# A change to a kernel

A Trainium2 kernel in raw Bass. Each change is traced through the code before it is run; then its result is given, and at the end why.

## The inputs

From the reference program:

~~~python
D_MODEL = 1024
BATCH = 1
SEQ = 256
DEPTH = 2
CHUNK = 64
Q_BLOCK = 128
NORM_EPS = 1e-6
POOL_WIDTH = D_MODEL // 4
POOL_GROUPS = 4
POOL_GROUP_DIM = POOL_WIDTH // POOL_GROUPS
POOL_WINDOWS = (2, 4, 8, 16)
CONV_WIDTH = D_MODEL // 4
CONV_K = 3
SGU_WIDTH = D_MODEL // 4
SGU_GROUPS = 4
SGU_GROUP_DIM = SGU_WIDTH // SGU_GROUPS
SGU_SEG = 128
DIFF_HEADS = 4
DIFF_QK_DIM = 64
DIFF_V_DIM = 2 * DIFF_QK_DIM
ATTN_WIDTH = DIFF_HEADS * DIFF_V_DIM
REL_BUCKETS = 32
REL_MAX_DIST = 128
N_SOFTMAX_MAPS = 2 * DIFF_HEADS
N_BRANCH = 4
D_FF = 2816
N_EXPERTS = 8
TOP_K = 2
D_FF_EXPERT = 3584
N_DENSE = (DEPTH + 1) // 2
N_MOE = DEPTH // 2
OFF_POOL = 0
OFF_CONV = OFF_POOL + POOL_WIDTH
OFF_SGU = OFF_CONV + 3 * CONV_WIDTH
OFF_ATTN = OFF_SGU + 2 * SGU_WIDTH
OFF_GATE = OFF_ATTN + 3 * ATTN_WIDTH
IN_COLS = OFF_GATE + N_BRANCH * D_MODEL
N_MEM = 256
GROUP_WIDTH = 512
D_MIX = 4 * GROUP_WIDTH
RET_HEADS = 4
RET_HEAD_DIM = 128
RET_CHUNK = 128
ROPE_BASE = 10000.0
SSD_HEADS = 8
def setup_inputs(seed=0):
    out = dict(first_inputs(seed))
    for name, value in second_inputs(seed + 1).items():
        if name != "x":
            out[name + "_2"] = value
    return out
def setup_inputs(seed=0):
    import zlib
    import numpy as np
    out = dict(_drawn_inputs(seed))
    spreads = {}
    factors = {'sgu_ln_g': 3.755,
     'k_norm_g': 2.695,
     'post_norm_g_2': 3.976,
     'conv_b_2': 3.446,
     'd_skip_2': 8.0,
     'ssd_norm_g_2': 5.257,
     'mem_norm_g_2': 8.0}
    for name, (base, spread) in spreads.items():
        noise = np.random.default_rng([zlib.crc32(name.encode()), seed]).standard_normal(out[name].shape)
        drawn = base * np.exp(spread * noise) if base else spread * noise
        out[name] = jnp.asarray(drawn.astype(out[name].dtype))
    for name, factor in factors.items():
        out[name] = (out[name] * factor).astype(out[name].dtype)
    return out
~~~

## The kernel

This version passes the check below. Parts that the changes do not touch are left out, as marked.

~~~python
import math
from contextlib import ExitStack
import numpy as np
import concourse.bass as bass
from concourse import mybir
F32 = mybir.dt.float32
U32 = mybir.dt.uint32
I32 = mybir.dt.int32
ALU = mybir.AluOpType
ACT = mybir.ActivationFunctionType
AX = mybir.AxisListType
P = 128
# ... lines 13 to 15 left out
LAYERS = 2
EPS = 1e-6
WIDE = 512
# ... lines 19 to 25 left out
D_FF, EXPERTS, D_EXP = 2816, 8, 3584
FF_PAIRS = [(j * WIDE, min(WIDE, D_FF - j * WIDE)) for j in range(-(-D_FF // WIDE))]
EX_PAIRS = D_EXP // WIDE
# ... lines 29 to 32 left out
SSD_H, SSD_P = 8, 64
CONV2 = 4
OFF2 = {"RQ": 0, "RK": 512, "RV": 1024, "RG": 1536, "X0": 2048, "X1": 2560, "Z": 3072, "DT": 3584,
        "SQ": 3592, "SK": 4104, "SV": 4616, "SG": 5128, "MQ": 5640, "MG": 6152}
FIRST_LOADS = 25
# ... lines 38 to 43 stand in the diff
def common_constants():
    i = np.arange(P)
    t, s = i[:, None], i[None, :]
    parts = [t == s, t + s == P - 1, t <= s, t < s, t >= s, np.ones((P, P)), np.broadcast_to(s, (P, P))]
    return np.concatenate([np.asarray(x, np.float32) for x in parts], axis=1)
# ... lines 49 to 79 left out
    for h in range(4):
        lg = math.log(1.0 - 2.0 ** (-5.0 - h))
        parts.append(cut(lambda k, q, lg=lg: np.where(k <= q, np.exp((q - k) * lg), 0.0) * HD ** -0.5))
    return np.concatenate([np.asarray(x, np.float32) for x in parts], axis=1)
# ... lines 84 to 90 stand in the diff
                s = (s + 1) % self.n
            order.append(s)
            if name[:2] in kept or name[0] in kept:
                held.add(s)
            s = (s + 1) % self.n
        self.next = s
        seen = [0] * self.n
        for name, s in zip(names, order):
            assert name not in self.place, name
# ... lines 100 to 110 stand in the diff
    w = [("Q", l), ("K", l), ("V", l), ("UV", l), ("A", l), ("C", l), ("BR1", l)]
    w += [("G", l, 0, 0), ("G", l, 0, 1), ("G", l, 1, 0), ("G", l, 1, 1), ("BR2", l), ("G", l, 2, 0), ("G", l, 2, 1)]
    w += [("BR3", l), ("G", l, 3, 0), ("G", l, 3, 1), ("WO", l, 0), ("WO", l, 1)]
    if l == 0:
        for j in range(len(FF_PAIRS)):
            w += [("FG", j), ("FU", j)]
        w += [("FD", k) for k in range(-(-FF_CH // 4))]
    return w
def expert_tiles(r):
    w = []
    for j in range(EX_PAIRS):
        w += [("EG", r, j), ("EU", r, j)]
    return w + [("ED", r, k) for k in range(EX_CH // 4)]
def norm_jobs(*tag):
    return [("X", *tag, b, hf) for b in range(TB) for hf in range(2)]
UNITS = [(qb, h) for qb in range(TB) for h in range(HEADS)]
# ... lines 127 to 129 left out
        for kind, lag in (("L", 0), ("AT", 1), ("PV", 2)):
# ... lines 131 to 135 left out
def first_jobs(l):
    j = norm_jobs("1", l) + ([("VEC",)] if l == 0 else []) + [("SW", l)]
    for n in ("Q", "K"):
        j += [(n, l, b) for b in range(TB)]
    j += [("QT", l, b) for b in range(TB)]
    j += [("V", l, b) for b in range(TB)]
    j += [("KT", l, b) for b in range(TB)]
    j += [("U", l), ("SV", l)]
    if l == 0:
        j += [("FLIP", m) for m in range(HEADS)]
    j += [("A", l), ("BG", l), ("PM", l), ("CG", l), ("HN", l), ("PY", l), ("SG", l)]
    for i in range(4):
        for n in range(2):
            j += [("G", l, i, n, b) for b in range(TB)]
            j += [(kind, l, u) for kind, u in attention_step(2 * i + n)]
            if i < 3:
                j += [("M", l, i, n, b) for b in range(TB)]
    j += [("M", l, 3, n, b) for n in range(2) for b in range(TB)]
    j += norm_jobs("M", l)
    j += [("WO", l, n, b) for n in range(2) for b in range(TB)]
    j += norm_jobs("2", l)
    return j
def ffn_jobs():
    j = []
    for p in range(len(FF_PAIRS)):
        j += [("FG", p, b) for b in range(TB)]
        if p:
            j += [("FT", p - 1, b) for b in range(TB)]
        j += [("FU", p, b) for b in range(TB)]
    j += [("FD", n, b) for n in range(2) for b in range(TB)]
    j += [("FT", len(FF_PAIRS) - 1, b) for b in range(TB)]
    return j
def expert_jobs(r):
    j = [("EG", r, 0)] + [("SC", r, b, n) for b in range(TB) for n in range(2)] + [("EU", r, 0), ("ST", r)]
    for p in range(1, EX_PAIRS):
        j += [("EG", r, p), ("ET", r, p - 1), ("EU", r, p)]
    j += [("Y", r, 0), ("Y", r, 1), ("ET", r, EX_PAIRS - 1), ("GX", r, 0), ("GX", r, 1)]
    return j
SECOND_TILES = ["MK", "MV", "X0", "X1", "Z", "DT", "MQ", "MG", "SQ", "SK", "SV", "SG", "RQ", "RK", "RV", "RG",
                "O1", "O3", "O2", "O0"]
SECOND_JOBS = (
    "MK0 MK1 MV0 MV1 P00 P01 P10 P11 XB0 XB1 XB2 XB3 Z0 Z1 DT MQ0 MQ1 XT0 XT1 CB0 CB1 AC MG0 MG1 "
    "LM0 LM1 AR0 SQ0 SQ1 AM0 AM1 LM2 LM3 PY0 AR1 SK0 SK1 PM0 PM1 AM2 AM3 PY1 AR2 SV0 SV1 "
# ... lines 179 to 202 stand in the diff
        def sb(name, shape, dt=F32):
            return ctx.enter_context(nc.sbuf_tensor(name, shape, dt))
        def sem(name):
            return ctx.enter_context(nc.semaphore(name))
        ring = sb("ring", [P, NSLOT, TILE])
# ... lines 208 to 226 left out
        def shaped(v, *shape):
# ... lines 228 to 230 left out
            return v.rearrange(f"p ({' '.join(names)}) -> p {' '.join(names)}",
                               **{k: s for k, s in zip(names[1:], shape[1:])})
# ... lines 233 to 239 left out
        A = Views()
# ... lines 241 to 243 left out
        pool_wd = A(LAYERS, 2, P)
        sgu_w = A(LAYERS, 4, P)
        sgu_b = A(LAYERS, 2, P)
        ln_row = A(LAYERS, 256)
        small = A(LAYERS, 32)
        lam_row = A(LAYERS, 4, QK)
        router = A(KC, EXPERTS)
# ... lines 251 to 293 left out
        C = Views()
        mask_strict, mask_incl = C(TRI), C(TRI)
        rope_c, rope_s = C(TB, P), C(TB, P)
        decay = C(4, TRI)
        par_all = C(LAYERS, 80)
        par = C(96)
        post_row = C(D)
        ssd_row = C(512)
        memT = C(KC, SEQ)
        kmT = C(4, SEQ)
        qmT = C(4, SEQ)
        vm = C(TB, 512)
        gm = C(TB, 512)
        xbc = C(8, SEQ + 4)
        xz = C(2 * TB, 512)
        xh, zs = xz[:, 0:TB, :], xz[:, TB:2 * TB, :]
        q2T = C(4, SEQ)
        k2T = C(4, SEQ)
        v2 = C(TB, 512)
        g2 = C(TB, 512)
        yT = C(16, SEQ)
        w1 = C(4, TRI)
        tmpd = C(TB, P)
        small2 = C(256)
# ... lines 318 to 329 left out
        bank = [ctx.enter_context(nc.psum_tensor(f"bank{k}", [P, WIDE], F32)) for k in range(NBANK)]
        bias_dram = nc.dram_tensor("bias_by_distance", [MAPS, REL], F32, kind="Internal")
        tile_full = [sem(f"tile_full{k}") for k in range(NSLOT)]
        tile_free = [sem(f"tile_free{k}") for k in range(NSLOT)]
        bank_full = [sem(f"bank_full{k}") for k in range(NBANK)]
        bank_free = [sem(f"bank_free{k}") for k in range(NBANK)]
        f_tile_full = [sem(f"f_tile_full{k}") for k in range(NSLOT)]
        f_tile_free = [sem(f"f_tile_free{k}") for k in range(NSLOT)]
        f_bank_full = [sem(f"f_bank_full{k}") for k in range(NBANK)]
        f_bank_free = [sem(f"f_bank_free{k}") for k in range(NBANK)]
        x_in, common_in, first_in, zeroed = sem("x_in"), sem("common_in"), sem("first_in"), sem("zeroed")
        vec_ready, vec_out, brev_in = sem("vec_ready"), sem("vec_out"), sem("brev_in")
        norm_r, norm_x = sem("norm_r"), sem("norm_x")
        lam_dot, lam_exp, lam_done = sem("lam_dot"), sem("lam_exp"), sem("lam_done")
        qk_sq, qk_ss, qk_r, qk_n = sem("qk_sq"), sem("qk_ss"), sem("qk_r"), sem("qk_n")
        sgu_t, sgu_var, sgu_r, sgu_n = sem("sgu_t"), sem("sgu_var"), sem("sgu_r"), sem("sgu_n")
        yb_ready, yc_ready = sem("yb_ready"), sem("yc_ready")
        att_max, att_p, att_mix = sem("att_max"), sem("att_p"), sem("att_mix")
        o_sqd, o_ss, o_r, o_n = sem("o_sqd"), sem("o_ss"), sem("o_r"), sem("o_n")
# ... lines 349 to 354 stand in the diff
                                                               sem("dt_ln"), sem("da_ready"), sem("na_ready"))
        a_exp = sem("a_exp")
        mm_max, mm_p = sem("mm_max"), sem("mm_p")
        seg_ready, seg_exp, seg_w = sem("seg_ready"), sem("seg_exp"), sem("seg_w")
        ssd_y, ssd_sq, ssd_n = sem("ssd_y"), sem("ssd_sq"), sem("ssd_n")
        sb_abs, sb_ln, sb_sp, sb_d, sb_w = sem("sb_abs"), sem("sb_ln"), sem("sb_sp"), sem("sb_d"), sem("sb_w")
        ret_q, ret_w, ret_var, ret_r, ret_y = sem("ret_q"), sem("ret_w"), sem("ret_var"), sem("ret_r"), sem("ret_y")
        post_sq, post_done = sem("post_sq"), sem("post_done")
        dve_step, act_step, pool_step = sem("dve_step"), sem("act_step"), sem("pool_step")
# ... lines 364 to 371 stand in the diff
        def fr(job):
            r, s = (banks_f, f_bank_free) if job in banks_f.place else (banks, bank_free)
            return s[r.slot(job)], 1
        def out_of(job):
            r = banks_f if job in banks_f.place else banks
            return bank[r.slot(job)]
        def at(i, per, n):
            return n if i is None else i * per + n
        class Steps:
            def __init__(self, eng, s):
                self.eng, self.s, self.n, self.i, self.per = eng, s, 0, None, 0
            def link(self, ins):
                ins.then_inc(self.s, 1)
                self.n += 1
                self.eng.wait_ge(self.s, self.n if self.i is None else self.n + self.i * self.per)
            def loop(self, i, per):
                self.i, self.per, self.start = i, per, self.n
            def end(self, trips):
                assert self.n - self.start == self.per, (self.n - self.start, self.per)
                self.n, self.i = self.start + trips * self.per, None
        def tile_view(name, k, n):
            r = tiles_f if name in tiles_f.place else tiles
            return ring[:, r.slot(name), 0:k * n].rearrange("p (k n) -> p k n", n=n)
# ... lines 395 to 397 left out
        def sources(name, e=None):
            kind, w_in = name[0], t["w_in"]
            if kind in ("Q", "K", "V", "UV", "A", "C", "G"):
                l = name[1]
                off = {"Q": OFF_ATTN, "K": OFF_ATTN + ATTN, "V": OFF_ATTN + 2 * ATTN, "UV": OFF_SGU, "A": 0,
                       "C": OFF_CONV + 256}.get(kind)
                if kind == "G":
                    off = OFF_GATE + name[2] * D + name[3] * WIDE
                return KC, WIDE, halves(w_in[l, :, off:off + WIDE], KC)
            if kind == "BR1":
                v = [t[n][name[1]].rearrange("(k p) n -> p k n", p=P) for n in ("w_branch_pool", "w_branch_conv")]
                return 4, D, [(0, 2, v[0]), (2, 4, v[1])]
            if kind == "BR2":
                return 2, D, halves(t["w_branch_sgu"][name[1]], 2)
            if kind == "BR3":
                return 4, D, halves(t["w_branch_attn"][name[1]], 4)
            if kind == "WO":
                return KC, WIDE, halves(t["w_out"][name[1], :, name[2] * WIDE:(name[2] + 1) * WIDE], KC)
            if kind in ("FG", "FU"):
                a, w = FF_PAIRS[name[1]]
                a += D_FF * (kind == "FU")
                return KC, w, halves(t["ffn_w_gate_up"][0, :, a:a + w], KC)
            if kind == "FD":
                k = min(4, FF_CH - 4 * name[1])
                return k, D, halves(t["ffn_w_down"][0, name[1] * WIDE:name[1] * WIDE + k * P, :], k)
            if kind in ("EG", "EU"):
                a = name[2] * WIDE + D_EXP * (kind == "EU")
                return KC, WIDE, halves(t["moe_w_gate_up"][0, e, :, a:a + WIDE], KC)
            if kind == "ED":
                return 4, D, halves(t["moe_w_down"][0, e, name[2] * WIDE:(name[2] + 1) * WIDE, :], 4)
            raise KeyError(name)
        def sources2(name, l):
# ... lines 430 to 432 left out
            if name[0] == "O":
                a = int(name[1]) * 512
                return 4, D, halves(t["w_out_2"][l, a:a + 512, :], 4)
            w = 8 if name == "DT" else 512
# ... lines 437 to 439 left out
        def _(sp):
            def load(name, what, i=None):
                r, fu, fe = ((tiles_f, f_tile_full, f_tile_free) if name in tiles_f.place
                             else (tiles, tile_full, tile_free))
                k, n, parts = what
                if i is not None or r.freed(name) > 0:
                    sp.wait_ge(fe[r.slot(name)], r.freed(name, i))
                if i is not None:
                    sp.sem_inc(tile_asked, 1)
                v = tile_view(name, k, n)
                for a, b, src in parts:
                    sp.dma_start(v[:, a:b, :], src).then_inc(fu[r.slot(name)], 16)
            for l in range(LAYERS):
                for name in first_tiles(l):
                    load(name, sources(name))
# ... lines 455 to 461 stand in the diff
                    for name in expert_tiles("f"):
                        load(name, sources(name, e), e)
                sp.wait_ge(f_done, 1)
            with sp.Fori(0, LAYERS) as l:
                for name in SECOND_TILES:
                    load(name, sources2(name, l), l)
            sp.wait_ge(h_new, LAYERS + 1)
            sp.dma_start(t["out"][0].rearrange("(b p) d -> p b d", p=P), h[:]).then_inc(out_done, 16)
            sp.wait_ge(out_done, 16)
        @block.tensor
        def _(pe):
            def begin(job, i=None):
                r, s = (banks_f, f_bank_free) if job in banks_f.place else (banks, bank_free)
                if i is not None or r.freed(job) > 0:
# ... lines 476 to 481 stand in the diff
                r, s = (tiles_f, f_tile_full) if name in tiles_f.place else (tiles, tile_full)
                pe.wait_ge(s[r.slot(name)], r.before(name, i) * 32 + 32)
                return tile_view(name, k, n)
# ... lines 485 to 492 stand in the diff
                for c in range(k):
                    mm = pe.matmul(o[:, 0:n], lhs(c), w[:, c, col:col + n], start=c == 0, stop=c == k - 1)
                mm.then_inc(*end(job))
            def cols(job, w, groups, i=None):
# ... lines 497 to 514 left out
            def attention(kind, l, u):
# ... lines 516 to 532 left out
                elif kind == "PV":
                    pe.wait_ge(*drained(("AT", l, u)))
                    if u == 0:
                        pe.wait_ge(*drained(("V", l, 1)))
# ... lines 537 to 540 left out
            def mixer(l):
# ... lines 542 to 544 left out
                    pe.matmul(begin(("VEC",))[0:MAPS, 0:REL], rel_tab, rel_hot, start=True,
                              stop=True).then_inc(*end(("VEC",)))
                turn(("SW", l), [sgu_w[:, l, g, :] for g in range(4)])
                pe.wait_ge(*drained(("X", "1", l, 1, 1)))
                for n in ("Q", "K"):
# ... lines 550 to 556 stand in the diff
                        turn((name, l, b), [src[:, b, k * P:(k + 1) * P] for k in range(HEADS)])
                heads("QT", q_n, 0)
# ... lines 559 to 565 stand in the diff
                o = begin(("SV", l))
                for b in range(TB):
                    for c in range(KC):
# ... lines 569 to 575 stand in the diff
                        o = begin(("FLIP", m))
                        for k in range(2):
                            mm = pe.matmul(o[:, k * SEQ:(k + 1) * SEQ], flip, brev[:, 2 * m + k, :],
                                           start=True, stop=True)
                        mm.then_inc(*end(("FLIP", m)))
                w = tile(("A", l), KC, WIDE)
                o = begin(("A", l))
                for b in range(TB):
                    for c in range(KC):
                        mm = pe.matmul(o[:, b * 256:(b + 1) * 256], xT[:, c, b * P:(b + 1) * P], w[:, c, 0:256],
# ... lines 586 to 592 stand in the diff
                    a = (g % 2) * GRP
                    for b in range(TB):
                        mm = pe.matmul(o[a:a + GRP, (g // 2) * SEQ:(g // 2 + 1) * SEQ],
                                       a_in[:, b, g * GRP:(g + 1) * GRP], pool_m[:, g, b, :],
                                       start=b == 0, stop=b == TB - 1)
                mm.then_inc(*end(("PM", l)))
# ... lines 599 to 605 stand in the diff
                    mm = pe.matmul(o[:, g * SEQ:(g + 1) * SEQ], pool_wd[:, l, g, :], poolT[:, g, :],
                                   start=True, stop=True)
                mm.then_inc(*end(("PY", l)))
                pe.wait_ge(sgu_n, at(l, 2, 2))
# ... lines 610 to 620 left out
                def project(i, n):
# ... lines 622 to 624 left out
                    for b in range(TB):
                        o = begin(("M", l, i, n, b))
# ... lines 627 to 630 left out
                        mm.then_inc(*end(("M", l, i, n, b)))
                br1 = tile(("BR1", l), 4, D)
                w_b[0], w_b[1] = br1[:, 0:2, :], br1[:, 2:4, :]
                for i in range(4):
                    if i == 2:
                        w_b[2] = tile(("BR2", l), 2, D)
                    if i == 3:
                        w_b[3] = tile(("BR3", l), 4, D)
                    for n in range(2):
# ... lines 640 to 664 stand in the diff
                last = len(FF_PAIRS) - 1
                def turn_hidden(p):
                    for b in range(TB):
                        pe.wait_ge(*drained(("FU", p, b)))
                        turn(("FT", p, b), [hid[:, p % 2, b, k * P:(k + 1) * P] for k in range(FF_PAIRS[p][1] // P)])
                for p, (_, n) in enumerate(FF_PAIRS):
# ... lines 671 to 683 stand in the diff
                    pe.wait_ge(*drained(("FT", k, 1)))
                    for (n, b), o in acc.items():
                        for c in range(w.shape[1]):
                            mm = pe.matmul(o[:, :], hidT[:, 4 * k + c, b * P:(b + 1) * P],
                                           w[:, c, n * WIDE:(n + 1) * WIDE], start=k + c == 0,
# ... lines 689 to 695 stand in the diff
                pe.wait_ge(*ready)
                for hf, job in enumerate(jobs):
                    o = begin(job, i)
                    for k in range(4):
# ... lines 700 to 710 left out
            def experts(r, sel_sem):
                gather([("GX0", r, 0), ("GX0", r, 1)], (sel_sem, 1))
                pe.wait_ge(*drained(("GX0", r, 1)))
                with pe.Fori(0, EXPERTS) as e:
# ... lines 715 to 721 stand in the diff
                    up("EG", 0)
                    scatter("SC", r, e)
                    up("EU", 0)
                    turn(("ST", r), [selw[:, b, :] for b in range(TB)], e)
                    for p in range(1, EX_PAIRS):
                        up("EG", p)
                        turn_hidden(p - 1)
                        up("EU", p)
                    acc = [begin(("Y", r, n), e) for n in range(2)]
                    for k in range(EX_PAIRS):
                        w = tile(("ED", r, k), 4, D, e)
                        pe.wait_ge(*drained(("ET", r, k), e))
                        for n in range(2):
                            for c in range(4):
                                mm = pe.matmul(acc[n][:, :], hidT[:, 4 * k + c, 0:P], w[:, c, n * WIDE:(n + 1) * WIDE],
# ... lines 737 to 743 stand in the diff
                            gather([("GX", r, 0), ("GX", r, 1)], (sel_sem, e + 2), e)
                    pe.wait_ge(*drained(("Y", r, 1), e))
                    pe.wait_ge(*drained(("Y", r, 0), e))
                    pe.wait_ge(*drained(("GX", r, 1), e))
# ... lines 748 to 764 left out
            pe.matmul(o[:, 16:24], ones, mask[:, 0:8], start=True, stop=False)
            pe.matmul(o[:, 16:24], ones, mask[:, 8:16], start=False, stop=True).then_inc(*end(("RK",)))
            experts("m", sel_ready)
            pe.wait_ge(moe_done, 1)
# ... lines 769 to 777 stand in the diff
                def loaded(name, n=WIDE):
                    return tile(name, 4 if name[0] == "O" else KC, D if name[0] == "O" else n, l)
                def by_cols(name, jobs):
# ... lines 781 to 792 stand in the diff
                    pe.matmul(o[:, SEQ:TRI], key[:, P:SEQ], query[:, P:SEQ], start=True,
                              stop=True).then_inc(*end(job))
                def apply_causal(o, a, n, w, v):
                    pe.matmul(o[:, a[0]:a[0] + n], w[:, 0:P], v(0), start=True, stop=True)
# ... lines 797 to 851 left out
                def out_tile(k, first=False, last=False):
                    w = loaded(f"O{k}")
                    if first:
                        for n in range(2):
                            for b in range(TB):
                                acc[n, b] = begin(f"OY{n}{b}", l)
                    for (n, b), o in acc.items():
                        for c in range(4):
                            mm = pe.matmul(o[:, :], yT[:, 4 * k + c, b * P:(b + 1) * P], w[:, c, n * WIDE:(n + 1) * WIDE],
# ... lines 861 to 867 stand in the diff
                norm_turn("P", xs, lambda b: (norm_x, 10 + 2 * l + b + 1), l)
                pe.wait_ge(*drained("P11", l))
                by_cols("X0", ["XB0", "XB1"])
                by_cols("X1", ["XB2", "XB3"])
                by_rows("Z", ["Z0", "Z1"])
                w = loaded("DT", 8)
                o = begin("DT", l)
                for b in range(TB):
                    for c in range(KC):
# ... lines 877 to 883 stand in the diff
                    turn(f"XT{b}", [xbc[:, k, 3 + b * P:3 + (b + 1) * P] for k in range(4)], l)
                for g in range(2):
                    causal(f"CB{g}", xbc[:, 4 + g, 3:3 + SEQ], xbc[:, 6 + g, 3:3 + SEQ])
                pe.wait_ge(da_ready, l + 1)
# ... lines 888 to 914 left out
                by_rows("SV", ["SV0", "SV1"])
# ... lines 916 to 949 left out
                out_tile(1, first=True)
# ... lines 951 to 966 left out
                out_tile(0, last=True)
        @block.gpsimd
        def _(pool):
            early = [(rel_hot, t["bucket_columns"]), (rel_tab, t["rel_bias"]),
                     (arena[:, 0:2304], t["first_constants"])]
            for l in range(LAYERS):
# ... lines 973 to 987 left out
            with nc.allow_non_contiguous_dma(reason="small parameters, features on partitions"):
# ... lines 989 to 991 left out
                for l in range(LAYERS):
# ... lines 993 to 996 left out
            assert len(early) + 2 * LAYERS == FIRST_LOADS, len(early) + 2 * LAYERS
# ... lines 998 to 1004 left out
            with nc.allow_non_contiguous_dma(reason="small parameters, features on partitions"):
                for l in range(LAYERS):
# ... lines 1007 to 1017 left out
            with pool.Fori(0, LAYERS) as l:
# ... lines 1019 to 1022 left out
        def _(act):
# ... lines 1024 to 1029 left out
            def inv_root(out, ss, n, signal=None):
                steps.link(act.activation(out, ss, ACT.Ln, scale=1.0 / n, bias=EPS))
                ins = act.activation(out, out, ACT.Exp, scale=-0.5)
                if signal is None:
# ... lines 1034 to 1046 left out
            def attention(kind, l, u):
                if kind == "L":
                    qb, _ = UNITS[u]
# ... lines 1050 to 1059 left out
                elif kind == "AT":
                    qb, _ = UNITS[u]
# ... lines 1062 to 1077 left out
            def mixer(l):
# ... lines 1079 to 1082 left out
                else:
                    norm(lambda b: drained(("FD", 1, b)))
# ... lines 1085 to 1094 left out
                for b in range(TB):
                    copy_out(v_t[:, b, :], ("V", l, b))
# ... lines 1097 to 1099 left out
                act.wait_ge(*full(("SV", l)))
                act.activation(flat(vg), out_of(("SV", l))[:, :], ACT.Gelu).then_inc(*fr(("SV", l)))
# ... lines 1102 to 1104 left out
                copy_out(bgT, ("BG", l))
# ... lines 1106 to 1112 left out
                for i in range(4):
                    for n in range(2):
                        g = 2 * i + n
                        if g >= 2:
                            pi, pn = (g - 2) // 2, (g - 2) % 2
                            if pi == 0:
                                act.wait_ge(*drained(("M", l, 0, pn, 1)))
                            else:
                                act.wait_ge(merged_up, at(l, 12, 4 * (pi - 1) + 2 * pn + 2))
                        for b in range(TB):
                            act.wait_ge(*full(("G", l, i, n, b)))
                            act.activation(gate[:, g % 2, b, :], out_of(("G", l, i, n, b))[:, :],
                                           ACT.Sigmoid).then_inc(*fr(("G", l, i, n, b)))
                        for kind, u in attention_step(g):
                            attention(kind, l, u)
                for b in range(TB):
                    for hf in range(2):
                        copy_out(xT[:, 4 * hf:4 * hf + 4, b * P:(b + 1) * P], ("X", "M", l, b, hf))
                norm(lambda b: drained(("WO", l, 1, b)))
# ... lines 1132 to 1134 left out
            def ffn():
                for p, (_, n) in enumerate(FF_PAIRS):
                    for b in range(TB):
                        if p >= 2:
                            act.wait_ge(*drained(("FU", p - 2, b)))
                        silu_gate(silu[:, p % 2, b, 0:n], ("FG", p, b), n)
                    if p:
                        turned(p - 1)
                turned(len(FF_PAIRS) - 1)
            def turned(p):
                k = FF_PAIRS[p][1] // P
                for b in range(TB):
                    copy_out(hidT[:, 4 * p:4 * p + k, b * P:(b + 1) * P], ("FT", p, b), n=k * P)
            def experts(r):
                with act.Fori(0, EXPERTS) as e:
                    for p in range(EX_PAIRS):
                        if p >= 2:
                            act.wait_ge(*drained(("EU", r, p - 2), e))
                        silu_gate(silu[:, p % 2, 0, :], ("EG", r, p), WIDE, e)
                        if p:
                            copy_out(hidT[:, 4 * p - 4:4 * p, 0:P], ("ET", r, p - 1), e)
                    copy_out(hidT[:, 4 * EX_PAIRS - 4:4 * EX_PAIRS, 0:P], ("ET", r, EX_PAIRS - 1), e)
                    copy_out(y_e[:, 0, :], ("Y", r, 0), e)
# ... lines 1158 to 1163 left out
            act.wait_ge(moe_done, 1)
# ... lines 1165 to 1171 left out
            with act.Fori(0, LAYERS) as l:
# ... lines 1173 to 1281 left out
                for b in range(TB):
                    for n in range(2):
                        act.wait_ge(*full(f"OY{n}{b}", l))
                        steps.link(act.activation(xs[:, b, 0:WIDE], out_of(f"OY{n}{b}")[:, :], ACT.Square,
# ... lines 1286 to 1290 left out
            steps.end(LAYERS)
        @block.vector
        def _(dve):
            steps = Steps(dve, dve_step)
            link = steps.link
            def norm(tag, n0, gain, src=h, i=None):
# ... lines 1297 to 1299 left out
                for b in range(TB):
                    for hf in range(2):
# ... lines 1302 to 1305 left out
                        if gain is None:
# ... lines 1307 to 1356 left out
            def mixer(l):
# ... lines 1358 to 1374 left out
                for n, (name, dst) in enumerate((("Q", q_n), ("K", k_n))):
# ... lines 1376 to 1380 left out
                    for b in range(TB):
# ... lines 1382 to 1385 left out
                        dve.sem_inc(qk_n, 1)
                        dve.sem_inc(*fr((name, l, b)))
# ... lines 1388 to 1391 left out
                dve.wait_ge(*drained(("SV", l)))
# ... lines 1393 to 1409 left out
                dve.wait_ge(*drained(("BG", l)))
                dve.wait_ge(*drained(("CG", l)))
                dve.wait_ge(*full(("HN", l)))
                link(dve.memset(zT[:, :, 0:2], 0.0))
                dve.tensor_tensor(zT[:, :, 2:2 + SEQ], cgT, shaped(out_of(("HN", l))[:, :], 2, SEQ),
                                  ALU.mult).then_inc(*fr(("HN", l)))
                dve.wait_ge(*drained(("HN", l)))
# ... lines 1417 to 1428 left out
                dve.sem_inc(*fr(("SG", l)))
                dve.tensor_tensor(ycT, ycT, uT, ALU.mult).then_inc(yc_ready, 1)
                def merge(i, n):
                    for b in range(TB):
                        job = ("M", l, i, n, b)
                        dve.wait_ge(*drained(("G", l, i, n, b)))
# ... lines 1435 to 1454 left out
                for n in range(2):
                    for b in range(TB):
                        job = ("WO", l, n, b)
# ... lines 1458 to 1460 left out
                for b in range(TB):
                    dve.wait_ge(*drained(("WO", l, 1, b)))
                norm(("2", l), lambda b: 4 * l + 2 + b + 1, gains[:, 2 + l, :])
            def ffn():
                for p, (_, n) in enumerate(FF_PAIRS):
                    for b in range(TB):
                        if p >= 2:
                            dve.wait_ge(*full(("FT", p - 2, b)))
                        dve.wait_ge(*drained(("FG", p, b)))
                        dve.wait_ge(*full(("FU", p, b)))
                        dve.tensor_tensor(hid[:, p % 2, b, 0:n], silu[:, p % 2, b, 0:n],
                                          out_of(("FU", p, b))[:, 0:n], ALU.mult).then_inc(*fr(("FU", p, b)))
                for n in range(2):
                    for b in range(TB):
                        dve.wait_ge(*full(("FD", n, b)))
                        v = h[:, b, n * WIDE:(n + 1) * WIDE]
                        dve.tensor_tensor(v, v, out_of(("FD", n, b))[:, :], ALU.add).then_inc(*fr(("FD", n, b)))
                for b in range(TB):
                    dve.wait_ge(*drained(("FD", 1, b)))
            def route():
# ... lines 1481 to 1514 left out
                mask = shaped(rt[:, 122:138], TB, 8)
                link(dve.tensor_scalar(pos[:, :, 0:8], shaped(o[:, 0:16], TB, 8), 1.0, None, ALU.add))
                link(dve.tensor_tensor(pos[:, :, 0:8], pos[:, :, 0:8], mask, ALU.mult))
                link(dve.tensor_scalar(pos[:, :, 0:8], pos[:, :, 0:8], 1.0, None, ALU.subtract))
# ... lines 1519 to 1524 stand in the diff
                comb = shaped(rt[:, 104:122], TB, 9)
                pos = shaped(rt[:, 138:156], TB, 9)
                one = rt[:, 165:167].unsqueeze(2)
                two = rt[:, 167:169].unsqueeze(2)
# ... lines 1529 to 1552 left out
            def experts(r, offset, signal):
                choose(0, offset, signal)
                gathered([("GX0", r, 0), ("GX0", r, 1)])
                with dve.Fori(0, EXPERTS) as e:
                    steps.loop(e, DVE_E + (1 if offset else 0))
                    def gate_up(p):
                        if p >= 2:
                            dve.wait_ge(*full(("ET", r, p - 2), e))
                        dve.wait_ge(*drained(("EG", r, p), e))
                        dve.wait_ge(*full(("EU", r, p), e))
                        dve.tensor_tensor(hid[:, p % 2, 0, :], silu[:, p % 2, 0, :], out_of(("EU", r, p))[:, :],
                                          ALU.mult).then_inc(*fr(("EU", r, p)))
# ... lines 1565 to 1569 left out
                    for p in range(1, EX_PAIRS):
                        gate_up(p)
                    gathered([("GX", r, 0), ("GX", r, 1)], e)
                    dve.wait_ge(*full(("Y", r, 1), e))
                    dve.tensor_copy(y_e[:, 1, :], out_of(("Y", r, 1))[:, :]).then_inc(*fr(("Y", r, 1)))
                steps.end(EXPERTS)
# ... lines 1576 to 1581 left out
            dve.sem_inc(moe_done, 1)
            more = dve.value_load(flag_word)
            with dve.If(more > 0):
# ... lines 1585 to 1589 left out
                dve.sem_inc(f_done, 1)
                steps.s, steps.n = dve_step, start
            link(dve.memset(tmpd, 0.0))
            dve.sem_inc(h_new, 1)
# ... lines 1594 to 1596 left out
            with dve.Fori(0, LAYERS) as l:
# ... lines 1598 to 1603 left out
                def mem_probs(u):
                    dve.wait_ge(mm_p, at(l, 4, u + 1))
                    dve.sem_inc(*fr(f"LM{u}"))
# ... lines 1607 to 1628 left out
                def segment_maps(k):
                    dve.wait_ge(seg_exp, at(l, 4, k + 1))
                    dve.sem_inc(*fr(f"AR{k}"))
# ... lines 1632 to 1639 left out
                def ssd_out(k):
# ... lines 1641 to 1647 left out
                    dve.sem_inc(*fr(f"PY{k}"))
# ... lines 1649 to 1668 left out
                def stick_less(hd):
# ... lines 1670 to 1672 left out
                    dve.sem_inc(sb_d, 1)
                    dve.sem_inc(*fr(f"TS{hd}"))
# ... lines 1675 to 1679 left out
                def rotate(job, dst, b):
# ... lines 1681 to 1686 left out
                    dve.sem_inc(*fr(job))
                    link(dve.tensor_tensor(shaped(dst[:, b, :], 4, P), ra, rb, ALU.add))
                    dve.sem_inc(ret_q, 1)
# ... lines 1690 to 1716 left out
                dve.wait_ge(*full("DT", l))
                link(dve.tensor_tensor(shaped(s2[:, 0:16], TB, 8), shaped(out_of("DT")[:, 0:16], TB, 8),
                                       under(par[:, 56:64], TB), ALU.add))
                dve.sem_inc(*fr("DT"))
# ... lines 1721 to 1732 left out
                dve.sem_inc(*fr("AC"))
# ... lines 1734 to 1774 left out
                dve.sem_inc(ssd_n, 1)
# ... lines 1776 to 1795 left out
                dve.sem_inc(bn_asked, 1)
# ... lines 1797 to 1812 left out
                for b in range(TB):
                    dve.wait_ge(post_sq, at(l, 2, b + 1))
                    for n in range(2):
                        o = out_of(f"OY{n}{b}")
                        y = yo[:, b, n * WIDE:(n + 1) * WIDE]
                        dve.scalar_tensor_tensor(out=y, in0=o[:, :], scalar=s2[:, 188 + b:189 + b],
                                                 in1=post_row[:, n * WIDE:(n + 1) * WIDE], op0=ALU.mult,
                                                 op1=ALU.mult).then_inc(*fr(f"OY{n}{b}"))
                        dve.wait_ge(*drained(f"OY{n}{b}", l))
                    link(dve.tensor_tensor(h[:, b, :], h[:, b, :], yo[:, b, :], ALU.add))
                dve.sem_inc(h_new, 1)
            steps.end(LAYERS)
INPUTS = {
# ... lines 1826 to 1830 left out
    "ffn_w_gate_up": (1, D, 2 * D_FF), "ffn_w_down": (1, D_FF, D), "router_w": (1, D, EXPERTS),
    "moe_w_gate_up": (1, EXPERTS, D, 2 * D_EXP), "moe_w_down": (1, EXPERTS, D_EXP, D),
# ... lines 1833 to 1854 left out
~~~

## The check

Each version is built for the chip and then run in the instruction-level simulator with its race detector on. The run must end, and the outputs must be finite and agree with the reference within bounds. A version can fail by a data race, a semaphore race, a deadlock, NaN or inf, wrong values, a read of memory that it has not written, or a refusal by the build. The simulator fills memory that was never written with NaN and refuses most reads of bytes that still belong to an earlier tile.

## Change 1, to the kernel above

~~~diff
--- before.py
+++ after.py
@@ -38,6 +38,7 @@
 SECOND_LOADS = 15
 CAPACITY = 128
 DVE_E, DVE_2, ACT_2 = 4, 66, 23
+F_CREDIT = 6
 NSLOT = 5
 NBANK = 8
 TILE = 4096
@@ -84,7 +85,8 @@
 class Ring:
     def __init__(self, n, credit=0):
         self.n, self.used, self.place, self.credit, self.next = n, [0] * n, {}, credit, 0
-    def lay(self, names, trips=1, kept=()):
+        self.told, self.telling = [0] * n, {}
+    def lay(self, names, trips=1, kept=(), silent=()):
         order, held, s = [], set(), self.next
         for name in names:
             while s in held:
@@ -100,11 +102,20 @@
             self.place[name] = (s, self.used[s] + seen[s], order.count(s))
             seen[s] += 1
         self.used = [u + trips * p for u, p in zip(self.used, seen)]
+        loud = [(name, s) for name, s in zip(names, order) if name not in silent]
+        seen = [0] * self.n
+        for name, s in loud:
+            self.telling[name] = (self.told[s] + seen[s], sum(s == z for _, z in loud))
+            seen[s] += 1
+        self.told = [u + trips * p for u, p in zip(self.told, seen)]
     def slot(self, name):
         return self.place[name][0]
     def before(self, name, i=None):
         _, first, per = self.place[name]
         return first if i is None else first + i * per
+    def completed(self, name, i=None):
+        first, per = self.telling[name]
+        return (first if i is None else first + i * per) + 1
     def freed(self, name, i=None):
         return self.before(name, i) + self.credit
 def first_tiles(l):
@@ -179,24 +190,43 @@
     "PM2 PM3 LS0 PY2 AR3 SG0 SG1 LS1 TS0 PY3 YM0 YM1 RQ0 RQ1 PS0 LS2 TS1 RK0 RK1 PS1 LS3 TS2 YD0 YD1 "
     "RV0 RV1 PS2 TS3 QR0 QR1 RG0 RG1 PS3 KR0 KR1 OY00 OY01 OY10 OY11 LR0 LR1 YS0 YS1 "
     "LR2 LR3 PR0 PR1 PR2 PR3 YR0 YR1").split()
+def last_job(tile):
+    kind = tile if isinstance(tile, str) else tile[0]
+    if isinstance(tile, str):
+        special = {"X0": "XB1", "X1": "XB3", "DT": "DT", "O0": "OY11", "O1": None, "O2": None, "O3": None}
+        return special[tile] if tile in special else tile + "1"
+    if kind in ("EG", "EU"):
+        return tile
+    if kind == "ED":
+        return ("Y", tile[1], 1) if tile[2] == EX_PAIRS - 1 else None
+    if kind == "FD":
+        return ("FD", 1, 1) if tile[1] == len(FF_PAIRS) - 1 else None
+    if kind in ("BR1", "BR2", "BR3"):
+        return ("M", tile[1], int(kind[2]), 1, 1)
+    return {"UV": ("SV", tile[-1]), "A": ("BG", tile[-1]), "C": ("HN", tile[-1])}.get(kind, (*tile, 1))
+def closing(names):
+    return {last_job(name): name for name in names if last_job(name) is not None}
 def kernel_program(nc, t):
     tiles, banks = Ring(NSLOT), Ring(NBANK)
+    closes = {}
+    for names in (first_tiles(0), first_tiles(1), expert_tiles("m"), expert_tiles("f"), SECOND_TILES):
+        closes.update(closing(names))
     for l in range(LAYERS):
         tiles.lay(first_tiles(l))
-        banks.lay(first_jobs(l))
+        banks.lay(first_jobs(l), silent=closes)
         if l == 0:
-            banks.lay(ffn_jobs(), kept=("FD",))
+            banks.lay(ffn_jobs(), kept=("FD",), silent=closes)
     banks.lay([("RT",), ("RK",), ("GX0", "m", 0), ("GX0", "m", 1)])
     tiles.lay(expert_tiles("m"), EXPERTS)
-    banks.lay(expert_jobs("m"), EXPERTS, kept=("Y",))
+    banks.lay(expert_jobs("m"), EXPERTS, kept=("Y",), silent=closes)
     banks.lay([("SCL", "m", b, n) for b in range(TB) for n in range(2)])
     banks.lay(norm_jobs("E"))
     tiles.lay(SECOND_TILES, LAYERS)
-    banks.lay(SECOND_JOBS, LAYERS, kept=("OY",))
-    tiles_f, banks_f = Ring(NSLOT, 1), Ring(NBANK, 1)
+    banks.lay(SECOND_JOBS, LAYERS, kept=("OY",), silent=closes)
+    tiles_f, banks_f = Ring(NSLOT, F_CREDIT), Ring(NBANK, F_CREDIT)
     banks_f.lay([("GX0", "f", 0), ("GX0", "f", 1)])
     tiles_f.lay(expert_tiles("f"), EXPERTS)
-    banks_f.lay(expert_jobs("f"), EXPERTS, kept=("Y",))
+    banks_f.lay(expert_jobs("f"), EXPERTS, kept=("Y",), silent=closes)
     banks_f.lay([("SCL", "f", b, n) for b in range(TB) for n in range(2)])
     ctx = ExitStack()
     with ctx:
@@ -349,6 +379,7 @@
         merged_up = sem("merged_up")
         rt_gap, rt_exp, rt_mask, rt_pos = sem("rt_gap"), sem("rt_exp"), sem("rt_mask"), sem("rt_pos")
         sel_ready, f_sel_ready, moe_done, f_done = sem("sel_ready"), sem("f_sel_ready"), sem("moe_done"), sem("f_done")
+        flag_ready = sem("flag_ready")
         second_in, mem_in, rows_in, h_new, mg_ready = (sem("second_in"), sem("mem_in"), sem("rows_in"), sem("h_new"),
                                                        sem("mg_ready"))
         conv_acc, conv_y, dt_abs, dt_ln, da_ready, na_ready = (sem("conv_acc"), sem("conv_y"), sem("dt_abs"),
@@ -364,8 +395,13 @@
         f_dve_step = sem("f_dve_step")
         out_done, tile_asked, bn_asked = sem("out_done"), sem("tile_asked"), sem("bn_asked")
         def full(job, i=None):
+            if job in closes:
+                return tile_used(closes[job], i)
             r, s = (banks_f, f_bank_full) if job in banks_f.place else (banks, bank_full)
-            return s[r.slot(job)], r.before(job, i) + 1
+            return s[r.slot(job)], r.completed(job, i)
+        def tile_used(name, i=None):
+            r, s = (tiles_f, f_tile_free) if name in tiles_f.place else (tiles, tile_free)
+            return s[r.slot(name)], r.freed(name, i) + 1
         def drained(job, i=None):
             r, s = (banks_f, f_bank_free) if job in banks_f.place else (banks, bank_free)
             return s[r.slot(job)], r.freed(job, i) + 1
@@ -455,7 +491,7 @@
             with sp.Fori(0, EXPERTS) as e:
                 for name in expert_tiles("m"):
                     load(name, sources(name, e), e)
-            sp.wait_ge(moe_done, 1)
+            sp.wait_ge(flag_ready, 1)
             over_any = sp.value_load(flag_word)
             with sp.If(over_any > 0):
                 with sp.Fori(0, EXPERTS) as e:
@@ -476,6 +512,8 @@
                     pe.wait_ge(s[r.slot(job)], r.freed(job, i))
                 return bank[r.slot(job)]
             def end(job):
+                if job in closes:
+                    return tile_end(closes[job])
                 r, s = (banks_f, f_bank_full) if job in banks_f.place else (banks, bank_full)
                 return s[r.slot(job)], 1
             def tile(name, k, n, i=None):
@@ -485,8 +523,6 @@
             def tile_end(name):
                 r, s = (tiles_f, f_tile_free) if name in tiles_f.place else (tiles, tile_free)
                 return s[r.slot(name)], 1
-            def used(name):
-                pe.drain().then_inc(*tile_end(name))
             def rows(job, w, lhs, n, i=None, col=0):
                 o = begin(job, i)
                 k = w.shape[1]
@@ -550,7 +586,6 @@
                     w = tile((n, l), KC, WIDE)
                     for b in range(TB):
                         rows((n, l, b), w, tok(b), WIDE)
-                    used((n, l))
                 def heads(name, src, first):
                     for b in range(TB):
                         pe.wait_ge(qk_n, at(l, 4, first + b + 1))
@@ -559,7 +594,6 @@
                 w = tile(("V", l), KC, WIDE)
                 for b in range(TB):
                     rows(("V", l, b), w, tok(b), WIDE)
-                used(("V", l))
                 heads("KT", k_n, 2)
                 w = tile(("UV", l), KC, WIDE)
                 cols(("U", l), w, (0, 1))
@@ -569,7 +603,6 @@
                         mm = pe.matmul(o[:, b * 256:(b + 1) * 256], xT[:, c, b * P:(b + 1) * P], w[:, c, 256:512],
                                        start=c == 0, stop=c == KC - 1)
                 mm.then_inc(*end(("SV", l)))
-                used(("UV", l))
                 if l == 0:
                     pe.wait_ge(brev_in, 16)
                     for m in range(HEADS):
@@ -586,7 +619,6 @@
                                        start=c == 0, stop=c == KC - 1)
                 mm.then_inc(*end(("A", l)))
                 cols(("BG", l), w, (2, 3))
-                used(("A", l))
                 pe.wait_ge(*drained(("A", l)))
                 o = begin(("PM", l))
                 for g in range(4):
@@ -599,7 +631,6 @@
                 w = tile(("C", l), KC, WIDE)
                 cols(("CG", l), w, (0, 1))
                 cols(("HN", l), w, (2, 3))
-                used(("C", l))
                 pe.wait_ge(*drained(("PM", l)))
                 o = begin(("PY", l))
                 for g in range(2):
@@ -640,25 +671,18 @@
                         w = tile(("G", l, i, n), KC, WIDE)
                         for b in range(TB):
                             rows(("G", l, i, n, b), w, tok(b), WIDE)
-                        used(("G", l, i, n))
                         for kind, u in attention_step(2 * i + n):
                             attention(kind, l, u)
                         if i < 3:
                             project(i, n)
-                    if i == 1:
-                        used(("BR1", l))
-                    if i == 2:
-                        used(("BR2", l))
                 for n in range(2):
                     project(3, n)
-                used(("BR3", l))
                 norm_turn(("M", l), merged, lambda b: (merged_up, at(l, 12, 12)))
                 pe.wait_ge(*drained(("X", "M", l, 1, 1)))
                 for n in range(2):
                     w = tile(("WO", l, n), KC, WIDE)
                     for b in range(TB):
                         rows(("WO", l, n, b), w, tok(b), WIDE)
-                    used(("WO", l, n))
                 norm_turn(("2", l), xs, lambda b: (norm_x, 4 * l + 2 + b + 1))
                 pe.wait_ge(*drained(("X", "2", l, 1, 1)))
             def ffn():
@@ -671,13 +695,11 @@
                     w = tile(("FG", p), KC, n)
                     for b in range(TB):
                         rows(("FG", p, b), w, tok(b), n)
-                    used(("FG", p))
                     if p:
                         turn_hidden(p - 1)
                     w = tile(("FU", p), KC, n)
                     for b in range(TB):
                         rows(("FU", p, b), w, tok(b), n)
-                    used(("FU", p))
                 acc = {(n, b): begin(("FD", n, b)) for n in range(2) for b in range(TB)}
                 for k in range(last + 1):
                     w = tile(("FD", k), min(4, FF_CH - 4 * k), D)
@@ -689,7 +711,8 @@
                                            stop=4 * k + c == FF_CH - 1)
                         if k == last:
                             mm.then_inc(*end(("FD", n, b)))
-                    used(("FD", k))
+                    if k < last:
+                        mm.then_inc(*tile_end(("FD", k)))
                     if k == 0:
                         turn_hidden(last)
             def gather(jobs, ready, i=None):
@@ -715,7 +738,6 @@
                     def up(kind, p):
                         w = tile((kind, r, p), KC, WIDE, e)
                         rows((kind, r, p), w, lambda c: xgT[:, c, :], WIDE, e)
-                        used((kind, r, p))
                     def turn_hidden(p):
                         pe.wait_ge(*drained(("EU", r, p), e))
                         turn(("ET", r, p), [hid[:, p % 2, 0, k * P:(k + 1) * P] for k in range(4)], e)
@@ -737,7 +759,6 @@
                                                start=k + c == 0, stop=4 * k + c == EX_CH - 1)
                             if k == EX_PAIRS - 1:
                                 mm.then_inc(*end(("Y", r, n)))
-                        used(("ED", r, k))
                         if k == 0:
                             turn_hidden(EX_PAIRS - 1)
                         if k == 3:
@@ -769,9 +790,9 @@
             more = pe.value_load(flag_word)
             with pe.If(more > 0):
                 for s in range(NSLOT):
-                    pe.sem_inc(f_tile_free[s], 1)
+                    pe.sem_inc(f_tile_free[s], F_CREDIT)
                 for s in range(NBANK):
-                    pe.sem_inc(f_bank_free[s], 1)
+                    pe.sem_inc(f_bank_free[s], F_CREDIT)
                 experts("f", f_sel_ready)
             norm_turn(("E",), xs, lambda b: (norm_x, 8 + b + 1))
             with pe.Fori(0, LAYERS) as l:
@@ -781,12 +802,10 @@
                     w = loaded(name)
                     for k, job in enumerate(jobs):
                         cols(job, w, (2 * k, 2 * k + 1), l)
-                    used(name)
                 def by_rows(name, jobs, n=WIDE):
                     w = loaded(name, n)
                     for b, job in enumerate(jobs):
                         rows(job, w, tok(b), n, l)
-                    used(name)
                 def causal(job, key, query):
                     o = begin(job, l)
                     pe.matmul(o[:, 0:SEQ], key[:, 0:P], query, start=True, stop=True)
@@ -861,7 +880,8 @@
                                            start=first and c == 0, stop=last and c == 3)
                         if last:
                             mm.then_inc(*end(f"OY{n}{b}"))
-                    used(f"O{k}")
+                    if not last:
+                        mm.then_inc(*tile_end(f"O{k}"))
                 pe.wait_ge(mg_ready, l + 1)
                 by_cols("MK", ["MK0", "MK1"])
                 by_rows("MV", ["MV0", "MV1"])
@@ -877,7 +897,6 @@
                         mm = pe.matmul(o[:, b * 8:(b + 1) * 8], xT[:, c, b * P:(b + 1) * P], w[:, c, :],
                                        start=c == 0, stop=c == KC - 1)
                 mm.then_inc(*end("DT"))
-                used("DT")
                 by_cols("MQ", ["MQ0", "MQ1"])
                 pe.wait_ge(conv_y, at(l, 4, 4))
                 for b in range(TB):
@@ -1519,6 +1538,7 @@
                 link(dve.tensor_reduce(rt[:, 164:165], o[:, 16:24], AX.X, ALU.max))
                 dve.sem_inc(*fr(("RK",)))
                 link(dve.tensor_scalar(rt[:, 200:201].bitcast(I32), rt[:, 164:165], float(CAPACITY), None, ALU.is_gt))
+                dve.sem_inc(flag_ready, 1)
                 link(dve.memset(flat(y_e), 0.0))
                 link(dve.memset(flat(selT), 0.0))
             def choose(e, offset, signal):
~~~

### Trace

1. Hunks in order.
- Constants: `F_CREDIT = 6`.
- `Ring`: new `told`, `telling`, argument `silent`, method `completed`; jobs in `silent` no longer count toward `bank_full`.
- `last_job`/`closing`/`closes`: map a tile to the bank job that ends its use; the `lay` calls take `silent=closes`; f rings get credit 6.
- New semaphore `flag_ready`.
- `full` and `end` go to `tile_free` for jobs in `closes`; `tile_used` is new.
- SP waits on `flag_ready` instead of `moe_done` before reading `flag_word`.
- PE: `used` (a drain plus an increment of `tile_free`) is deleted, with its calls in `mixer`, `ffn`, `experts`, `by_cols`, `by_rows`, `out_tile` and for `DT`. Two replacements appear: `mm.then_inc(*tile_end(("FD", k)))` and `mm.then_inc(*tile_end(f"O{k}"))`.
- The f credits in the `If` become `F_CREDIT`.
- DVE: `dve.sem_inc(flag_ready, 1)`.

2. Ring counts. For an unlooped `lay`, `completed` is the number of loud earlier jobs in the slot plus 1. PE sends `bank_full` only for jobs outside `closes`, through `end`. Both sides test the same dictionary, so count and increments agree. Looped lays use `first + i * per`, where `per` counts loud jobs of that slot only, and `told` grows by `trips * p`. Could `full` look up a silent name in `telling`? `if job in closes: return tile_used(...)` comes first. Closed.

3. Is each closing job the last user of its tile? ("UV", l) maps to ("SV", l), issued after ("U", l). ("A", l) maps to ("BG", l), issued after the ("A", l) matmuls. ("C", l) maps to ("HN", l). ("Q", l) maps to ("Q", l, 1), the second of `for b in range(TB)`. BR1 maps to ("M", l, 1, 1, 1): `project(i, n)` runs for i = 0 and 1 on that tile, and the last is i = 1, n = 1, b = 1. BR2 and BR3 likewise end at ("M", l, 2, 1, 1) and ("M", l, 3, 1, 1). X0 ends at XB1, X1 at XB3, and DT at the job of the same name. The bodies of `cols` and some call sites in the second layer are left out, so those ends are not checked here.

4. Is one increment on the last matmul enough without the drain? The earlier matmuls that read the tile come before it on the same queue. The Trainium skill's TensorE page says that matmuls start and complete in program order and that one increment on the last is sound. So `tile_free` arrives after every read by those matmuls, and the same increment tells ACT or DVE that the bank is ready.

5. FD in `ffn`. FF_PAIRS has 6 entries (2816/512 rounded up), so `last` = 5. For k = 0..4, `if k < last: mm.then_inc(*tile_end(("FD", k)))` frees the tile. At k = 5, `end(("FD", 1, 1))` does it, because `last_job` gives ("FD", 1, 1) for index 5, and (1, 1) is the final entry of `acc`. Six tiles, six increments. Balanced.

6. `out_tile`. O1, O3 and O2 use `if not last: mm.then_inc(*tile_end(f"O{k}"))`; O0 uses `end("OY11")`. Four tiles, four increments. Balanced.

7. ED in `experts`, the third loop that shares accumulators. `last_job` returns ("Y", r, 1) only when `tile[2] == EX_PAIRS - 1`, and None otherwise. EX_PAIRS = 3584/512 = 7, so only ("ED", r, 6) is in `closes`. What frees ED0..ED5? The printed loop is:
- `w = tile(("ED", r, k), 4, D, e)`, a wait on `tile_full`;
- the wait on `drained(("ET", r, k), e)`;
- the matmuls of `acc[n]`, with `if k == EX_PAIRS - 1: mm.then_inc(*end(("Y", r, n)))`;
- formerly `used(("ED", r, k))`, now deleted with nothing in its place;
- `if k == 0: turn_hidden(EX_PAIRS - 1)` and the gather at k = 3.

`turn_hidden` and `gather` end their own jobs, ET and GX, which are not in `closes`. So six tiles per trip give no `tile_free` increment. The question is whether the loader needs them.

8. Slots by hand. `first_tiles(0)` has 7 + 7 + 5 = 19 mixer tiles, then 12 FG/FU and 6 FD, 37 in all. `first_tiles(1)` adds 19, for 56. With five slots taken in turn and nothing held, slot 0 receives indices 0, 5, ..., 55, which is 12 tiles, and the ring continues at slot 1. `expert_tiles("m")` has 14 EG/EU and 7 ED, 21 names; name index j goes to slot (1 + j) % 5.
- Slot 0: j = 4 (EG2), j = 9 (EU4), j = 14 (ED0), j = 19 (ED5). Their `before` at trip 0 are 12, 13, 14, 15.
- For ED5 at e = 0 the loader runs `sp.wait_ge(fe[r.slot(name)], r.freed(name, i))`, that is `tile_free[0] >= 15`.
- Increments available: 12 from the first part, 1 from EG2, 1 from EU4, total 14. ED0 sends none.

SP therefore stops at ED5 in the first trip. Could another queue raise `tile_free[0]`? Only PE's `end` and `tile_end` touch it, and later tiles of that slot come after ED5.

9. Who waits on SP? PE passes ED0 to ED4 (slots 0, 1, 2, 3, 4). Their own loads need earlier EG/EU frees, which `end(("EG", ...))` and `end(("EU", ...))` supply. At k = 5 PE executes `pe.wait_ge(s[...], r.before(name, i) * 32 + 32)` on `tile_full[0]`, whose DMA is never issued. PE then never ends the Y jobs; ACT waits at `full(("Y", r, 0))`, DVE waits at `full(("Y", r, 1), e)`, and `moe_done` never rises. The loop over `EXPERTS` is unconditional for "m", so input data cannot avoid this.

10. Flag move. `rt[:, 200:201]` is written under `link`, which waits for that instruction on DVE; then `dve.sem_inc(flag_ready, 1)`. SP issues its `flag_word` load after its wait on `flag_ready`, so the early signal itself is ordered. With an overflow, SP would start the f loads sooner, but each waits for `freed` of at least 6 on `f_tile_free`, which only PE's credit inside its `If` gives. No fault here, though the stall above comes first.

11. The f credit. `drained` and `tile_used` add `self.credit` through `freed`; PE adds `F_CREDIT` to both families; `completed` adds none, and `bank_full` receives no credit. Consistent. The same ED omission would stall the "f" loop as well.

12. Weighing. Mixer, FFN and second-part balances hold on the printed lines. The deleted ED release leaves `tile_free[0]` at 14 against a wait for 15 in the first expert trip, on every schedule. Nothing seen earlier races or produces bad values. The forecast is a hang, with SP at the load of ED5 and PE waiting for that tile.

Verdict before the run: it deadlocks (chance of passing: 3 in 100).

### Result

The version deadlocked.

~~~text
DeadlockException: Deadlock detected!
simulate(): machine quiescent with 7 timeline(s) still parked — deadlock:
  Core 0: PE waits for SP, SP waits for PE.
  The program has branches, so an instruction said to be still to come may never run.
  Core 0: PE is stuck at I-3147 (RegisterAlu, just before kernel.py:758): tile_full0 (Sem100) is 480 and must be >= 512. SP I-284 (DMACopy, kernel.py:487) adds 16 on each pass of its loop, and SP is stuck in that loop at I-471; 15 more instructions would add to it.
  Core 0: SP is stuck at I-471 (EventSemaphore, just before kernel.py:487): tile_free0 (Sem105) is 14 and must be >= 15. PE I-2901 (Matmult, kernel.py:530) adds 1 on each pass of its loop, and PE is stuck in that loop at I-3147; 5 more instructions would add to it.
  Core 0: ACT is stuck at I-5199 (Activation, kernel.py:1065): bank_full6 (Sem116) is 21 and must be >= 22. PE I-2826 (Matmult, kernel.py:732) adds 1 on each pass of its loop, and PE is stuck in that loop at I-3147; 10 more instructions would add to it.
  Core 0: PL is stuck at I-4623 (DMACopy, kernel.py:1035): h_new (Sem194) is 0 and must be >= 1. DVE I-6815 (EventSemaphore, just before kernel.py:1318) would add 1, but comes 80 instructions after I-6647, where DVE is stuck; 1 more instruction would add to it.
  Core 0: DVE is stuck at I-6647 (TensorCopy, kernel.py:1594): tile_free1 (Sem106) is 14 and must be >= 16. PE I-2824 (Matmult, kernel.py:530) adds 1 on each pass of its loop, and PE is stuck in that loop at I-3147; 7 more instructions would add to it.
~~~

## Trying a fix

Steps 7 to 9 found this fault. SP holds tile_free0 at 14 of 15 at the ED5 load, and PE holds tile_full0 at 480 of 512. The deleted `used(("ED", r, k))` needs a replacement release for k = 0 to 5 on the tile's last matmul.

~~~diff
--- before.py
+++ after.py
@@ -760,4 +760,6 @@
                             if k == EX_PAIRS - 1:
                                 mm.then_inc(*end(("Y", r, n)))
+                        if k < EX_PAIRS - 1:
+                            mm.then_inc(*tile_end(("ED", r, k)))
                         if k == 0:
                             turn_hidden(EX_PAIRS - 1)
~~~

ED0 now lifts `tile_free[0]` to 15, so SP can load ED5. Six new increments plus the one through `end(("Y", r, 1))` make seven for seven ED tiles, and ED1 gives DVE the 16th on `tile_free[1]`. The increment follows both values of n, so no read of the tile comes after it. The remaining risk is a miscount in a left-out call site or a later fault that the stall hid; the printed balances make either unlikely. Chance of passing: 90 in 100.

The patched version passed the check.

The run confirms that the six missing frees were the fault; the patched version was not run on a chip. The patch cures it and gives up nothing of the change: each increment rides on a matmul already there. The forecast's "ED1 gives DVE the 16th on `tile_free[1]`" is false: ED1 gives the 15th, and ED6, through `end(("Y", r, 1))`, the 16th. The run does not prove the hunks one by one.

## Why change 1 failed

The rule that decides the case is the code's own semaphore arithmetic: a loader's wait that counts every earlier tile of a slot needs one increment from each of them. Before the change `used(("ED", r, k))` gave it for every k, whichever job ended on the tile. By the Trainium skill's TensorE page, matmuls complete in program order, so the last matmul can carry it. The same unsatisfiable waits would hang a chip (not run).

The trace in hindsight. The trace's forecast was right, and by the real cause. Steps 7, 8 and 9 decide it and hold: the deleted release without a substitute, the count in slot 0, and PE's wait for the ED5 load.

Step 3 left the ends of jobs in unprinted bodies unchecked; the patched version passes without altering them, which settles that doubt for the simulator. Step 10's early flag and step 11's credit also stand unaltered in the patched version. Step 11's stall of the "f" loop is the same omission, which the patch removes there too, since both loops call `experts`; that stall was not run.

To carry over. When explicit slot releases are folded into the final job's increment, list for every deleted release the instruction that now raises that semaphore; in each loop over several tiles sharing accumulators, check the tiles before the last, then count one slot up to its first reuse.
